# A change to a kernel

A Trainium2 kernel in raw Bass. Each change is traced through the code before it is run; then its result is given, and at the end why.

## The inputs

From the reference program:

~~~python
D_MODEL = 1024
BATCH = 1
SEQ = 256
DEPTH = 1
HEAD_DIM = 64
GRID_W = 64
NA_HEADS = 8
NA_KH = 8
NA_KW = 16
DIL_CONFIGS = ((128, 1), (512, 4), (2048, 16))
DIL_HEADS_PER_GROUP = 4
DIL_HEADS = DIL_HEADS_PER_GROUP * len(DIL_CONFIGS)
DIL_QBLOCK = 64
ROT_DIM = HEAD_DIM // 4
ROPE_THETA = 500000.0
D_FF = -(-8 * D_MODEL // (3 * 256)) * 256
EPS = 1e-6
NEG_INF = -1e30
WA = NA_HEADS * HEAD_DIM
WB = DIL_HEADS * HEAD_DIM
WB_OUT = DIL_HEADS_PER_GROUP * HEAD_DIM
W_IN = 3 * WA + 3 * WB + 2 * D_MODEL
f32 = jnp.float32
DEPTH_2 = 2
D_FF_2 = 2816
CONV_K = 4
SSM_EXPAND = 2
SSM_INNER = SSM_EXPAND * D_MODEL
SSM_HEAD_DIM = 64
SSM_HEADS = SSM_INNER // SSM_HEAD_DIM
SSM_GROUPS = 4
SSM_STATE = 128
SSM_CONV_DIM = SSM_INNER + 2 * SSM_GROUPS * SSM_STATE
SSM_CHUNK = 128
DN_HEADS = 8
DN_HEAD_K = 128
DN_HEAD_V = 128
DN_K_DIM = DN_HEADS * DN_HEAD_K
DN_V_DIM = DN_HEADS * DN_HEAD_V
DN_CONV_DIM = 2 * DN_K_DIM + DN_V_DIM
DN_CHUNK = 64
IN_DIM = sum(IN_SPLIT_SIZES)
def setup_inputs(seed=0):
    out = dict(first_inputs(seed))
    for name, value in second_inputs(seed + 1).items():
        if name != "x":
            out[name + "_2"] = value
    return out
def setup_inputs(seed=0):
    import zlib
    import numpy as np
    out = dict(_drawn_inputs(seed))
    spreads = {}
    factors = {'g_norm1': 8.0,
     'b_gate': 8.0,
     'g_qa': 8.0,
     'g_ka': 8.0,
     'g_qb': 8.0,
     'g_kb': 8.0,
     'rpb': 8.0,
     'ffn1_norm_2': 4.05,
     'ssm_conv_b_2': 3.076,
     'ssm_norm_2': 19.801,
     'dn_norm_2': 30.022,
     'ffn2_norm_2': 5.681,
     'final_norm_2': 8.712,
     'g_norm2': 3.449}
    for name, (base, spread) in spreads.items():
        noise = np.random.default_rng([zlib.crc32(name.encode()), seed]).standard_normal(out[name].shape)
        drawn = base * np.exp(spread * noise) if base else spread * noise
        out[name] = __import__('jax').numpy.asarray(drawn.astype(out[name].dtype))
    for name, factor in factors.items():
        out[name] = (out[name] * factor).astype(out[name].dtype)
    return out
~~~

## The kernel

This version passes the check below. Parts that the changes do not touch are left out, as marked.

~~~python
import concourse.bass as bass
from concourse import mybir
from contextlib import ExitStack
import numpy as np
F32 = mybir.dt.float32
F32R = mybir.dt.float32r
ACT = mybir.ActivationFunctionType
ALU = mybir.AluOpType
AX = mybir.AxisListType
P = 128
S = 256
D = 1024
KT = D // P
HD = 64
# ... lines 15 to 23 left out
NA_HEADS, DIL_SLOTS, DIL_GROUPS = 8, 4, 3
# ... lines 25 to 27 left out
XBC_TILES, QKV_TILES, ZS_TILES, ZD_TILES = 24, 24, 16, 8
CONV_TILES = XBC_TILES + QKV_TILES
# ... lines 30 to 35 left out
PANEL = 2048
RING = 3
PARTS = 2
ROUND = 6
ADA_FIRST, ADA_PANELS = 8, 24
# ... lines 41 to 43 left out
FFN_PANELS = 3 * HID_PAIRS
# ... lines 45 to 47 left out
Q_LAYERS = Q_FFN0 + FFN_PANELS
L_CONV = CONV_TILES // 2
L_ZS, L_ZD, L_GATES = ZS_TILES // 2, ZD_TILES // 2, KT
L_WIDE = L_CONV + L_ZS + L_ZD + L_GATES
L_PROJ, L_WOUT = 12, 4
LQ_FFN1 = 0
LQ_WIDE = LQ_FFN1 + FFN_PANELS
LQ_PROJ = LQ_WIDE + L_WIDE
# ... lines 56 to 64 left out
    at, out = 0, {}
# ... lines 66 to 74 left out
LEVELS = 5
UNITS_DN = 4 * LEVELS
TURNS_DN = 4 + UNITS_DN
# ... lines 78 to 83 left out
PLAIN = range(20, 26)
# ... lines 85 to 89 left out
CONSTS, CONSTS_N = columns([("ident", P), ("cum128", P), ("floor128", P), ("halves", 2), ("ident2", HD), ("pairs", HD),
                            ("levels", LEVELS * HD), ("select", 3 * P)])
ROPES, ROPES_N = columns([("swap", P), ("cos", S), ("sin", S), ("dil", DIL_GROUPS * 2 * S)])
DVE_B1, DVE_LAYER = 256, 512
def build_program(nc, w_stream, ada_stream, x_tok, final_row, pack1, pack2, consts, ropes, na_bias, out_tok):
    with ExitStack() as ctx:
        def sb(name, shape):
            return ctx.enter_context(nc.sbuf_tensor(name, shape, F32))
        def sem(name):
            return ctx.enter_context(nc.semaphore(name))
        ARENA_N = CONV_TILES * S + 10752
        ARENA = sb("ARENA", [P, ARENA_N])
# ... lines 102 to 104 left out
        ring = sb("ring", [P, RING, PANEL])
        H = sb("H", [P, 2, D])
        SQ = sb("SQ", [P, KT * S])
        U = SQ[:, :].rearrange("p (t n) -> p t n", t=KT)
        OUT = SQ[:, :].rearrange("p (t n) -> p t n", t=2)
        def sb_part(name, shape):
            return ctx.enter_context(nc.sbuf_tensor(name, shape, F32R))
        HI, LO = sb_part("HI", [P, PARTS, PANEL]), sb_part("LO", [P, PARTS, PANEL])
        UH, UL = sb_part("UH", [P, KT, S]), sb_part("UL", [P, KT, S])
# ... lines 114 to 117 left out
        CON = sb("CON", [P, CONSTS_N])
# ... lines 119 to 125 left out
        XPAD = sb("XPAD", [P, 2, 2, S + 3])
# ... lines 127 to 139 left out
        BIAS = region(2 * NA_HEADS * S).rearrange("p (m e t n) -> p m e t n", e=2, t=2, n=S)
        ROP = region(ROPES_N)
        SC_AT = taken[0]
        SC = region(2 * 1536).rearrange("p (b n) -> p b n", b=2)
# ... lines 144 to 154 left out
        ADA1 = ARENA[:, 0:ADA_FIRST * PANEL].rearrange("p (b n) -> p b n", b=ADA_FIRST)
# ... lines 156 to 160 left out
        GS = sb("GS", [P, 24])
# ... lines 162 to 205 left out
        bank_pair = [ctx.enter_context(nc.psum_tensor(f"banks{i}", [P, 1024], F32))[:, :].rearrange("p (b n) -> p b n", b=2)
                     for i in range(4)]
        bank = [bank_pair[i // 2][:, i % 2, :] for i in range(8)]
        BLOCKS = [(b, w, j) for j in range(2) for b, w in ((0, 0), (1, 0), (0, 1), (1, 1))]
        def part64(i):
            return slice(HD * i, HD * i + HD)
        def at_block(group, j):
            return slice(P * group + HD * j, P * group + HD * j + HD)
        def inverses(g):
            return TI[:, g, :].rearrange("p (b n) -> p b n", b=2)[:, :, 0:P]
        def inverse_block(b, w, j, g):
            return TI[part64(b ^ w), g, 2 * P * b + HD * j:2 * P * b + HD * j + HD]
        def matrix_block(b, w, j, g):
            return TI[part64(b ^ w), g, 2 * P * b + P + HD * j:2 * P * b + P + HD * j + HD]
        def turned_block(b, w, j, g):
            return TT[part64(b), g, at_block(b ^ w, j)]
# ... lines 222 to 230 stand in the diff
        gu_done, hid_product, hid_turned, hidh_ready = (
# ... lines 232 to 234 left out
        down_done = sem("down_done")
# ... lines 236 to 241 stand in the diff
        out_stored = sem("out_stored")
# ... lines 243 to 245 left out
        rms_ready, nrstd_ready, diag_ready, turned_done, u_ready = (
            sem("rms_ready"), sem("nrstd_ready"), sem("diag_ready"), sem("turned_done"), sem("u_ready"))
        wide_free = sem("wide_free")
# ... lines 249 to 283 left out
        first_ready, turn_done, turn_ready = sem("first_ready"), sem("turn_done"), sem("turn_ready")
        inv_u_done, inv_u_ready, inv_v_done, inv_ready = (
# ... lines 286 to 293 left out
        def con(name):
            return CON[:, CONSTS[name][0]:CONSTS[name][1]]
# ... lines 296 to 301 left out
        def tiles(x, t):
            return x.rearrange("p (t n) -> p t n", t=t)
# ... lines 304 to 309 left out
        FILL_B1_NORM1, FILL_B1_MERGE, FILL_B1_NORM2, FILL_LAYER = 0, 1, 2, 3
        FIRST_BANKS, TURN_BANKS, TURN_BANKS_WOUT = (3, 0, 1, 2), (6, 0, 1, 2), (2, 3, 0, 1)
        DOWNS_B1, DOWNS_LAYER = 2 + 3, 3 + 2 + 3
        block = ctx.enter_context(nc.Block())
        @block.sync
# ... lines 315 to 327 stand in the diff
                    load(r * RING + s, s)
            sp.dma_start(FINAL, final_row).then_inc(final_loaded, 16)
            for j in range(4):
                b, t = j // 2, j % 2
                cols = slice(b * 512, b * 512 + 512)
                sp.wait_ge(out_ready, j + 1)
                sp.dma_start(out_tok[:, t, cols], OUT[:, t, cols]).then_inc(out_stored, 16)
            sp.wait_ge(out_stored, 64)
# ... lines 336 to 349 stand in the diff
                pool.wait_ge(hi_ready, 2 * (q + 1 + panels))
                nc.gpsimd.tensor_tensor(LO[:, q % PARTS, :], ring[:, q % RING, :], HI[:, q % PARTS, :].bitcast(F32),
                                        ALU.subtract).then_inc(lo_ready, 2)
            def split_half(q, h, panels):
                pool.wait_ge(lo_ready, 2 * (q + panels) + h)
                pool.wait_ge(hi_ready, 2 * (q + panels) + h + 1)
                at = slice(h * PANEL // 2, (h + 1) * PANEL // 2)
                nc.gpsimd.tensor_tensor(LO[:, q % PARTS, at], ring[:, q % RING, at], HI[:, q % PARTS, at].bitcast(F32),
                                        ALU.subtract).then_inc(lo_ready, 1)
            split(Q_FFN0 + 1)
            for l in range(LAYERS):
                pool.wait_ge(ul_ready, KT * (FILL_LAYER + 4 * l))
# ... lines 362 to 376 left out
                for g in range(GROUPS):
                    pool.wait_ge(xdt_ready, 8 * l + g + 1)
                    nc.gpsimd.tensor_tensor(tiles(XEND[:, g * 512:(g + 1) * 512], 8),
                                            tiles(XDT[:, 0, g * 512:(g + 1) * 512], 8),
                                            spread(END_A[:, 8 * g:8 * g + 8], HD), ALU.mult).then_inc(xend_ready, 1)
                for i in range(ROW_BUFFERS, 16):
                    pool.wait_ge(seg_ready, 16 * l + i - ROW_BUFFERS + 1)
                    if i - ROW_BUFFERS >= 8:
                        pool.wait_ge(row_exp_ready, 8 * l + i - ROW_BUFFERS - 7)
# ... lines 386 to 396 stand in the diff
                at = slice(h * PANEL // 2, (h + 1) * PANEL // 2)
                return tiles(HI[:, q % PARTS, at], 2), tiles(LO[:, q % PARTS, at], 2)
# ... lines 399 to 403 left out
            def both(parts, f):
                return f(parts[0]), f(parts[1])
            def u_parts(k):
                return UH[:, k, :], UL[:, k, :]
            def turn_rows(n, p, to):
# ... lines 409 to 414 left out
                mm.then_inc(turned_done, 1)
            def scaled_turns(d, banks):
                pe.wait_ge(diag_ready, d + 1)
                for p in range(KT // 2):
# ... lines 419 to 423 left out
                    mm.then_inc(turned_done, 1)
            def rows_product(out, left, right, at, start, stop):
                (lh, ll), (rh, rl) = left, right
# ... lines 427 to 433 stand in the diff
                    both_k = [(k, e) for k in (2 * pair, 2 * pair + 1) for e in range(2)]
                    def part(left, k, e, right, start, stop):
# ... lines 436 to 441 stand in the diff
                        part(low, k, e, UH, start=False, stop=False)
                    pe.wait_ge(ul_ready, KT * fill + 2 * pair + 2)
                    for k, e in both_k:
                        mm = part(high, k, e, UL, start=False, stop=(k == KT - 1))
                return mm
            def wide(w, q, rounds, par, fill=None):
                if fill is not None:
                    src = both(panel(q, rounds), lambda x: tiles(x, KT))
                    pe.wait_ge(wide_free, w + 1)
                    both_tiles((bank[4 + par],), src, fill).then_inc(panel_used, 2)
# ... lines 452 to 459 stand in the diff
                    mm = product(bank[4 + par][:, e * S:(e + 1) * S], both(src, lambda x: x[:, k, e * P:(e + 1) * P]),
                                 u_parts(k), start=(k == 0), stop=(k == KT - 1))
                if e == 1:
                    mm.then_inc(panel_used, 2)
            def plain_half(w, q, rounds, par, e):
                if e == 0:
                    pe.wait_ge(panel_loaded[q % RING], 16 * (q // RING + 1) + 16 * (ROUND // RING) * rounds)
                    pe.wait_ge(wide_free, w + 1)
                src = tiles(ring[:, q % RING, :], KT)
# ... lines 469 to 471 left out
                mm.then_inc(*((panel_used, 2) if e == 0 else (lo_ready, 2)))
# ... lines 473 to 477 left out
                return nc.tensor.matmul(out, column.to_broadcast([P, P]), con("ident"), start=True, stop=True)
            def ffn(f, q0, rounds, fill, turns=None):
# ... lines 480 to 518 left out
                def down(i, q, rr, par, first=False, turning=None):
                    pe.wait_ge(hidden_ready, done + i + 1)
                    for e in range(2):
# ... lines 522 to 529 left out
                        mm.then_inc(panel_used, 1)
                        if e == 0 and turning is not None:
                            turn_hidden(*turning)
                def last_down(i, q, rr, par):
                    pe.wait_ge(hidden_ready, done + i + 1)
                    halves = [half_panel(q, e, rr) for e in range(2)]
                    for b in range(2):
                        for t in range(2):
# ... lines 538 to 541 left out
                            mm.then_inc(*((down_done, 1) if 2 * b + t < 3 else (panel_used, 2)))
# ... lines 543 to 550 left out
                gate_up(10, q0 + 29, rounds, 4)
                down(9, q0 + 31, rounds, 1, turning=(10, 0))
# ... lines 553 to 559 stand in the diff
                    src = tiles(ADA2[:, n % 2, :], KT)
                if n == ADA_FIRST:
                    pe.wait_ge(ada_taken, 1)
                for k in range(KT):
                    group = slice(k % 4 * 32, k % 4 * 32 + 32)
                    mm = nc.tensor.matmul(bank[6][group, 0:S], CPAD[:, k, 31 - n:63 - n], src[:, k, :],
# ... lines 566 to 568 left out
            def ada_columns(batch):
                pe.wait_ge(ada_taken, batch + 1)
                for e in range(2):
                    mm = nc.tensor.matmul(bank[7 - batch][:, 256 + 32 * e:288 + 32 * e], ADA_SUM[:, e * P:(e + 1) * P],
                                          FOLD, start=True, stop=True)
# ... lines 574 to 580 stand in the diff
            ada_columns(0)
            def head_sums(pr):
# ... lines 583 to 590 left out
                    mm = nc.tensor.matmul(bank[0 if first else 7][32 * g:32 * g + 32, 0:S], HALVES[:, 30 - 2 * s:62 - 2 * s],
                                          SQ[:, sq:sq + S], start=(s == 0), stop=(s == (1 if first else 2)))
# ... lines 593 to 598 stand in the diff
                    pe.wait_ge(scored, NA_UNITS)
# ... lines 600 to 616 left out
            def b1_half(q, e):
# ... lines 618 to 620 left out
                src = both(panel(q), lambda x: tiles(x, KT))
# ... lines 622 to 631 left out
            def turn(u):
                if u < NA_UNITS:
                    pe.wait_ge(scaled_ready, u + 1)
                    src, at = SC[:, u % 2, :], (0, S)
                else:
                    d, g = (u - NA_UNITS) // DIL_GROUPS, (u - NA_UNITS) % DIL_GROUPS
                    pe.wait_ge(scaled_ready, NA_UNITS + d + 1)
                    src, at = SC[:, d % 2, :], (g * S, (DIL_GROUPS + g) * S)
# ... lines 640 to 682 left out
            def gate_rows(i, at):
# ... lines 684 to 686 left out
                    pe.wait_ge(gate_rows_ready, 2)
# ... lines 688 to 694 stand in the diff
                head_sums(q - 1)
                ada_rows(ADA_FIRST + q)
# ... lines 697 to 699 left out
            ada_rows(ADA_FIRST + 5)
# ... lines 701 to 758 left out
            for i in range(2):
                src = both(panel(Q_PROJ1 + i), lambda x: tiles(x, 4))
# ... lines 761 to 767 left out
            src = both(panel(Q_PROJ1 + 2), lambda x: tiles(x, 2))
# ... lines 769 to 794 left out
            with pe.Fori(0, LAYERS) as l:
                rounds = l * L_ROUNDS
                fill = FILL_LAYER + 4 * l
                w0 = WIDE0 + L_WIDE * l
# ... lines 799 to 846 left out
                    mm = nc.tensor.transpose(bank[7][:, g * P:(g + 1) * P], CONV[:, B_TILE + g, 0:P], con("ident"))
# ... lines 848 to 898 left out
                        mm = nc.tensor.matmul(bank[banks[g]][:, 0:S], con("ident")[own, 32 * g + c:32 * g + c + 1].to_broadcast([32, P]),
                                              rows[own, :], start=True, stop=True)
# ... lines 901 to 911 left out
                def qk_spread(c):
                    pe.wait_ge(qkr_ready, 2 * l + c // 2 + 1)
                    if c:
                        pe.wait_ge(qk_ready, 4 * l + c)
# ... lines 916 to 924 stand in the diff
                        group_sum((j - 3) // 2)
# ... lines 926 to 969 left out
                def first_turn(g):
# ... lines 971 to 977 left out
                    else:
                        pe.wait_ge(turn_ready, TURNS_DN * l + g - 1)
# ... lines 980 to 984 left out
                    for b, w, j in BLOCKS:
                        e = 2 * w + j
                        mm = nc.tensor.matmul(to[part64(b ^ w), b, P + HD * j:P + HD * j + HD], con("ident")[part64(b), part64(b)],
                                              MT[part64(b), g, e * P + HD * b:e * P + HD * b + HD], start=True, stop=True)
                    for w in range(2):
                        for j in range(2):
                            e = 2 * w + j
# ... lines 992 to 1031 stand in the diff
                                              con("ident")[part64(b ^ w), part64(b ^ w)], start=True, stop=True)
                    mm.then_inc(turn_done, 1)
                def last_u(g):
                    if g == 0:
                        pe.wait_ge(inv_ready, UNITS_DN * (l + 1) - 3)
                        pe.wait_ge(inv_u_ready, UNITS_DN * (l + 1))
                    elif g == 1:
                        pe.wait_ge(inv_ready, UNITS_DN * (l + 1))
# ... lines 1040 to 1047 left out
                def last_v(g):
                    pe.wait_ge(last_u_ready, 4 * l + g + 1)
                    if g < 2:
                        pe.wait_ge(turn_ready, TURNS_DN * (l + 1))
# ... lines 1052 to 1115 left out
                for g in range(4):
# ... lines 1117 to 1128 stand in the diff
                last_u(1)
# ... lines 1130 to 1166 left out
                for c in range(4):
# ... lines 1168 to 1173 left out
                    for half in range(2):
                        src = both(panel(Q_LAYERS + LQ_PROJ + 3 * c + half, rounds), lambda x: tiles(x, KT))
# ... lines 1176 to 1185 left out
                    src = both(panel(Q_LAYERS + LQ_PROJ + 3 * c + 2, rounds), lambda x: tiles(x, KT))
# ... lines 1187 to 1195 left out
        def _(act):
# ... lines 1197 to 1200 left out
            def split_half(q, h, rounds=0):
                act.wait_ge(panel_loaded[q % RING], 16 * (q // RING + 1) + 16 * (ROUND // RING) * rounds)
                if q >= PARTS:
                    act.wait_ge(panel_used, 2 * (q - PARTS + ROUND * rounds) + h + 1)
                at = slice(h * PANEL // 2, (h + 1) * PANEL // 2)
                nc.scalar.activation(HI[:, q % PARTS, at], ring[:, q % RING, at], ACT.Copy).then_inc(hi_ready, 1)
            def split(q, rounds=0):
                split_half(q, 0, rounds)
                split_half(q, 1, rounds)
            def fill_high(counter, before):
                for k in range(KT // 2):
                    act.wait_ge(counter, before(k))
                    nc.scalar.activation(UH[:, 2 * k:2 * k + 2, :], U[:, 2 * k:2 * k + 2, :],
                                         ACT.Copy).then_inc(uh_ready, 2)
# ... lines 1215 to 1295 left out
            load_root()
# ... lines 1297 to 1305 stand in the diff
                                     scale=1.0 / HD).then_inc(hrms_ready, 1)
            def panel_out(q):
                split(q + PARTS)
                kind, i = B1_ORDER[q]
                act.wait_ge(panel_used, 2 * (q + 1))
                if kind == "value":
                    nc.scalar.activation(VT[:, :, i * S:(i + 1) * S], tiles(bank[4 + q % 2][:, :], 2),
                                         ACT.Copy).then_inc(wide_free, 1)
# ... lines 1314 to 1317 left out
                nc.scalar.activation(PROJ[:, at:at + 2, :], tiles(bank[4 + q % 2][:, :], 2), ACT.Copy).then_inc(wide_free, 1)
                if kind == "head":
                    act.wait_ge(wide_free, q + 3)
# ... lines 1321 to 1404 left out
            with act.Fori(0, LAYERS) as l:
                used0 = Q_LAYERS + L_PANELS * l
                rounds = L_ROUNDS * l
                fill = FILL_LAYER + 4 * l
                def ahead(q):
                    split(Q_LAYERS + q + PARTS, rounds)
# ... lines 1411 to 1493 left out
                                         CONV[:, 4 * g:4 * g + 4, :], ACT.Square).then_inc(ysq_ready, 1)
# ... lines 1495 to 1504 stand in the diff
                        act.wait_ge(yg_ready, 8 * l + j - 1)
                    nc.scalar.activation(tiles(ZT[:, j % 2, :], 2), tiles(bank[4 + j % 2][:, :], 2),
                                         ACT.Silu).then_inc(wide_free, 1)
                    if j < SCAN_CONV // 2:
                        for i in range(2):
                            conv_silu(L_CONV - SCAN_CONV + 2 * j + i)
# ... lines 1511 to 1522 left out
                def late_gate(j):
                    q = LQ_WIDE + L_CONV + L_ZS + j
                    ahead(q)
                    act.wait_ge(panel_used, 2 * (used0 + q + 1))
# ... lines 1527 to 1542 left out
                def first_turned(g):
                    act.wait_ge(turn_done, TURNS_DN * l + g + 1)
                    pair = bank_pair[1 if g % 2 == 0 else 3]
# ... lines 1546 to 1655 left out
        def _(dve):
# ... lines 1657 to 1677 left out
            def split_half(q, h, rounds=0):
                dve.wait_ge(hi_ready, 2 * (q + ROUND * rounds) + h + 1)
                at = slice(h * PANEL // 2, (h + 1) * PANEL // 2)
                nc.vector.tensor_tensor(LO[:, q % PARTS, at], ring[:, q % RING, at], HI[:, q % PARTS, at].bitcast(F32),
                                        ALU.subtract).then_inc(lo_ready, 1)
            def split(q, rounds=0):
                dve.wait_ge(hi_ready, 2 * (q + 1 + ROUND * rounds))
                nc.vector.tensor_tensor(LO[:, q % PARTS, :], ring[:, q % RING, :], HI[:, q % PARTS, :].bitcast(F32),
                                        ALU.subtract).then_inc(lo_ready, 2)
# ... lines 1687 to 1700 left out
                    ins = nc.vector.tensor_scalar(DIAG[:, t, :], con("ident"), NRSTD[:, t:t + 1], None, ALU.mult)
# ... lines 1702 to 1718 left out
            def scaled_fill(n, fill, gain, shift=None, banks=TURN_BANKS):
                for p in range(KT // 2):
                    dve.wait_ge(turned_done, 4 * n + p + 1)
                    for e in range(2):
                        k = 2 * p + e
                        nc.vector.tensor_scalar(U[:, k, :], bank[banks[p]][:, e * S:(e + 1) * S], gain[:, k:k + 1],
                                                None if shift is None else shift[:, k:k + 1], ALU.mult,
                                                *(() if shift is None else (ALU.add,))).then_inc(u_ready, 1)
                    if p:
                        fill_low(fill, p - 1)
                fill_low(fill, KT // 2 - 1)
# ... lines 1730 to 1777 left out
            def residual(j, src, scale):
                b, t = j // 2, j % 2
                cols = slice(b * 512, b * 512 + 512)
                if isinstance(scale, float):
                    nc.vector.scalar_tensor_tensor(H[:, t, cols], src, scale, H[:, t, cols],
                                                   ALU.mult, ALU.add).then_inc(residual_ready, 1)
                    return
                need(step(nc.vector.tensor_tensor(RTMP[:, j % 2, :], src, scale[:, cols], ALU.mult)))
                nc.vector.tensor_tensor(H[:, t, cols], H[:, t, cols], RTMP[:, j % 2, :], ALU.add).then_inc(residual_ready, 1)
# ... lines 1787 to 1789 left out
            def ada_take(batch):
                dve.wait_ge(ada_rows_done, (ADA_FIRST, ADA_PANELS)[batch])
                nc.vector.tensor_copy(ADA_SUM[:, :], bank[6][:, 0:S]).then_inc(ada_taken, 1)
            def ada_copy(batch):
                dve.wait_ge(ada_done, batch + 1)
                n = (slice(0, ADA_FIRST), slice(ADA_FIRST, ADA_PANELS))[batch]
                nc.vector.tensor_tensor(mods[:, :, n], tiles(bank[7 - batch][:, 256:320], 2)[:, :, n], b_ada[:, :, n],
                                        ALU.add).then_inc(ada_copied, 1)
# ... lines 1798 to 1818 stand in the diff
                nc.vector.reciprocal(HROOT[:, :], HROOT[:, :]).then_inc(hrstd_ready, 1)
            gains = [GS[:, 16:17]] * 2 + [pk1("g_ka")] * 2 + [GS[:, 17:18]] * 3 + [pk1("g_kb")] * 3
            def head_norm(pr):
                dve.wait_ge(hspread_done, pr // 2 + 1)
                x = PROJ[:, 2 * pr:2 * pr + 2, :]
                nc.vector.scalar_tensor_tensor(x, x, gains[pr], bank_pair[pr % 2][:, :, 0:S],
                                               ALU.mult, ALU.mult).then_inc(hnorm_ready, 1)
            def rotate(pr):
# ... lines 1827 to 1831 left out
                nc.vector.tensor_tensor(x, x, tiles(SQ[:, pr % 4 * 512:pr % 4 * 512 + 512], 2), ALU.add).then_inc(heads_ready, 1)
# ... lines 1833 to 1840 left out
            def na_score(n):
# ... lines 1842 to 1846 left out
                for e in range(2):
                    add = nc.vector.tensor_tensor(SC[:, n % 2, e * S:(e + 1) * S], bank[e][:, 0:S],
# ... lines 1849 to 1852 left out
            def dil_score(d, g):
# ... lines 1854 to 1857 left out
                for e in range(2):
                    at = (e * DIL_GROUPS + g) * S
                    add = nc.vector.tensor_tensor(SC[:, d % 2, at:at + S], bank[e][:, 0:S],
# ... lines 1861 to 1969 left out
            with dve.Fori(0, LAYERS) as l:
# ... lines 1971 to 1974 left out
                fill = FILL_LAYER + 4 * l
                def ahead(q):
                    split(Q_LAYERS + q + PARTS, rounds)
# ... lines 1978 to 2016 left out
                def convolve(j, b):
                    steps = 16 + 192 * l + 8 * j
                    dve.wait_ge(wide_free, WIDE0 + L_WIDE * l + j + 3)
                    for tap in (3, 2, 1, 0):
                        for e2 in range(2):
                            acc, src = conv_out[:, j, e2 * S:(e2 + 1) * S], XPAD[:, b, e2, tap:tap + S]
# ... lines 2023 to 2029 left out
                def convolve_tile(j, b, e2):
# ... lines 2031 to 2033 left out
                    for n, tap in enumerate((2, 1, 0)):
                        src, wt = XPAD[:, b, e2, tap:tap + S], w3[:, j, 4 * e2 + tap:4 * e2 + tap + 1]
# ... lines 2036 to 2072 left out
                def scan_out(m):
# ... lines 2074 to 2076 left out
                    for e2 in range(4):
                        x_ = CONV[:, 4 * g + e2, tok]
                        ins = nc.vector.scalar_tensor_tensor(x_, x_, pk2("ssm_d", 4 * g + e2),
                                                             bank[2 + m % 2][:, e2 * P:(e2 + 1) * P], ALU.mult, ALU.add)
                    ins.then_inc(y_taken, 1)
                for i in range(16):
                    mix(i)
                    if i % 2 == 0 and i >= 2:
                        scan_out(i // 2 - 1)
# ... lines 2086 to 2095 stand in the diff
                    rms = GRMS[:, GROUP_SLOT[g], :]
                    need(step(nc.vector.reciprocal(rms, rms)))
# ... lines 2098 to 2110 left out
                def qk_norm(c):
                    dve.wait_ge(qkb_done, 4 * l + c + 1)
                    for g in range(4):
# ... lines 2114 to 2124 stand in the diff
                    nc.vector.tensor_tensor(x_, x_, tiles(ZT[:, j % 2, :], 2), ALU.mult).then_inc(yg_ready, 1)
                    if j in (3, 5):
# ... lines 2127 to 2129 left out
                ahead(LQ_WIDE + L_CONV + L_ZS - 1)
# ... lines 2131 to 2148 left out
                def first_inverse(g):
# ... lines 2150 to 2159 left out
                    nc.vector.tensor_tensor(x_, each(con("ident2"), 4), x_, ALU.subtract).then_inc(first_ready, 1)
# ... lines 2161 to 2168 left out
                def inverse_masked(n):
                    dve.wait_ge(inv_u_done, UNITS_DN * l + n + 1)
                    if n >= 2:
                        dve.wait_ge(inv_v_done, UNITS_DN * l + n - 1)
                    v = n // 4
                    mask = con("levels")[:, v * HD:(v + 1) * HD]
                    nc.vector.tensor_tensor(UB[:, n % 2, 0:2 * P].rearrange("p (r j n) -> p r j n", r=2, j=2),
                                            bank_pair[0][:, :, 0:P].rearrange("p r (j n) -> p r j n", j=2),
                                            mask.unsqueeze(1).unsqueeze(1).to_broadcast([P, 2, 2, HD]),
                                            ALU.mult).then_inc(inv_u_ready, 1)
                def inverse_update(n):
                    g = n % 4
                    dve.wait_ge(inv_v_done, UNITS_DN * l + n + 1)
                    if n >= 4:
# ... lines 2183 to 2189 stand in the diff
                                            spread(BETA[:, g // 2, 4 * (g % 2):4 * (g % 2) + 4], P), ALU.mult).then_inc(vn_ready, 1)
                def right_side(b):
                    dve.wait_ge(ks_done, 2 * l + b + 1)
                    for e in range(4):
                        at = slice(e * P, (e + 1) * P)
# ... lines 2195 to 2349 left out
    for at in (0, HD):
# ... lines 2351 to 2374 left out
    at = np.where(seen, row_off * (2 * NA_KW - 1) + col_off, flat.shape[1] - 1)
# ... lines 2376 to 2430 left out
~~~

## The check

Each version is built for the chip and then run in the instruction-level simulator with its race detector on. The run must end, and the outputs must be finite and agree with the reference within bounds. A version can fail by a data race, a semaphore race, a deadlock, NaN or inf, wrong values, a read of memory that it has not written, or a refusal by the build. The simulator fills memory that was never written with NaN and refuses most reads of bytes that still belong to an earlier tile. The race detector takes semaphore waits and drains, with what follows from them, as order. Queue order serves between TensorE's matmuls and transposes, except in the row-tile case below; on another engine it does not order a compute instruction's write after an earlier compute instruction's read, whatever the distance. It also counts as data races, when nothing orders them, two engines on one PSUM bank and 32-partition quadrant, reads included; two matmuls from different row tiles of one tiling mode into one bank and quadrant; and two Pool instructions in which different Q7 cores both read or both write the same 16 partitions, the cores being counted from each operand's start partition. A wait on an engine's compute instruction covers its earlier compute instructions. Most reads of SBUF or PSUM bytes last written under another tensor's name are refused, padding included.

## Change 1, to the kernel above

~~~diff
--- before.py
+++ after.py
@@ -222,9 +222,8 @@
         panel_loaded = [sem(f"panel_loaded{i}") for i in range(RING)]
         hi_ready, lo_ready = sem("hi_ready"), sem("lo_ready")
         panel_used = sem("panel_used")
-        early_low = sem("early_low")
         uh_ready, ul_ready = sem("uh_ready"), sem("ul_ready")
-        ada1_loaded = [sem(f"ada1_loaded{i}") for i in range(ADA_FIRST // 2)]
+        ada1_loaded = [sem(f"ada1_loaded{i}") for i in range(ADA_FIRST // 2 + 1)]
         ada2_loaded = [sem(f"ada2_loaded{i}") for i in range(2)]
         ada_rows_done, ada_taken, ada_done, ada_copied = (
             sem("ada_rows_done"), sem("ada_taken"), sem("ada_done"), sem("ada_copied"))
@@ -236,6 +235,7 @@
         oth_ready, otl_ready = sem("oth_ready"), sem("otl_ready")
         branch_hi, branch_lo = sem("branch_hi"), sem("branch_lo")
         x_loaded, pack1_loaded, consts_loaded = sem("x_loaded"), sem("pack1_loaded"), sem("consts_loaded")
+        ident_loaded = sem("ident_loaded")
         bias_loaded = sem("bias_loaded")
         ropes_loaded, pack2_loaded = sem("ropes_loaded"), sem("pack2_loaded")
         fills_done = sem("fills_done")
@@ -315,13 +315,15 @@
         def _(sp):
             sp.dma_start(PK1[:, :], pack1).then_inc(pack1_loaded, 16)
             sp.dma_start(H[:, :, :], x_tok).then_inc(x_loaded, 16)
-            sp.dma_start(CON[:, :], consts).then_inc(consts_loaded, 16)
+            sp.dma_start(con("ident"), consts[:, 0:P]).then_inc(ident_loaded, 16)
             for i in range(ADA_FIRST):
-                sp.dma_start(ADA1[:, i, :], ada_stream[i]).then_inc(ada1_loaded[i // 2], 16)
+                sp.dma_start(ADA1[:, i, :], ada_stream[i]).then_inc(ada1_loaded[max(i // 2, i - 3)], 16)
             def load(q, slot):
                 sp.dma_start(ring[:, slot, :], w_stream[q]).then_inc(panel_loaded[slot], 16)
             for q in range(RING):
                 load(q, q)
+                if q == 1:
+                    sp.dma_start(CON[:, P:CONSTS_N], consts[:, P:CONSTS_N]).then_inc(consts_loaded, 16)
             with sp.Fori(1, N_PANELS // RING) as r:
                 for s in range(RING):
                     sp.wait_ge(lo_ready, 2 * ((r - 1) * RING + s + 1))
@@ -336,14 +338,21 @@
         @block.gpsimd
         def _(pool):
             pool.wait_ge(ada_rows_done, ADA_FIRST)
+            pool.wait_ge(hi_ready, 1)
             for b in range(2):
                 pool.dma_start(ADA2[:, b, :], ada_stream[ADA_FIRST + b]).then_inc(ada2_loaded[b], 16)
-            for b in range(2):
-                pool.dma_start(BIAS[:, 2 * b:2 * b + 2, :, :, :], na_bias[b]).then_inc(bias_loaded, 16)
-            pool.dma_start(ROP, ropes).then_inc(ropes_loaded, 16)
+            for k in range(KT // 2):
+                pool.wait_ge(uh_ready, 2 * k + 2)
+                at = slice(2 * k, 2 * k + 2)
+                nc.gpsimd.tensor_tensor(UL[:, at, :], U[:, at, :], UH[:, at, :].bitcast(F32), ALU.subtract).then_inc(ul_ready, 2)
             for n in range(ADA_FIRST + 2, ADA_PANELS):
                 pool.wait_ge(ada_rows_done, n - 1)
                 pool.dma_start(ADA2[:, n % 2, :], ada_stream[n]).then_inc(ada2_loaded[n % 2], 16)
+                if n in (ADA_FIRST + 2, ADA_FIRST + 3):
+                    b = n - ADA_FIRST - 2
+                    pool.dma_start(BIAS[:, 2 * b:2 * b + 2, :, :, :], na_bias[b]).then_inc(bias_loaded, 16)
+                if n == ADA_FIRST + 5:
+                    pool.dma_start(ROP, ropes).then_inc(ropes_loaded, 16)
             pool.wait_ge(consts_loaded, 16)
             def split(q, panels=0):
                 pool.wait_ge(lo_ready, 2 * (q + panels))
@@ -386,11 +395,8 @@
                     load_rows(i)
         @block.tensor
         def _(pe):
-            def panel(q, rounds=0, early=None):
-                if early is None:
-                    pe.wait_ge(lo_ready, 2 * (q + 1 + ROUND * rounds))
-                else:
-                    pe.wait_ge(early_low, early)
+            def panel(q, rounds=0):
+                pe.wait_ge(lo_ready, 2 * (q + 1 + ROUND * rounds))
                 return HI[:, q % PARTS, :], LO[:, q % PARTS, :]
             def half_panel(q, h, rounds=0):
                 pe.wait_ge(lo_ready, 2 * (q + ROUND * rounds) + h + 1)
@@ -427,7 +433,7 @@
                 nc.tensor.matmul(out, lh[:, at], rh, start=start, stop=False)
                 nc.tensor.matmul(out, lh[:, at], rl, start=False, stop=False)
                 return nc.tensor.matmul(out, ll[:, at], rh, start=False, stop=stop)
-            def both_tiles(outs, src, fill):
+            def both_tiles(outs, src, fill, halves=None):
                 one_bank = len(outs) == 1
                 high, low = src
                 for pair in range(KT // 2):
@@ -436,6 +442,8 @@
                         out = outs[0][:, e * S:(e + 1) * S] if one_bank else outs[e]
                         return nc.tensor.matmul(out, left[:, k, e * P:(e + 1) * P], right[:, k, :], start=start, stop=stop,
                                                 skip_group_check=True)
+                    if halves is not None and pair == 2:
+                        pe.wait_ge(lo_ready, halves + 2)
                     pe.wait_ge(uh_ready, KT * fill + 2 * pair + 2)
                     for k, e in both_k:
                         part(high, k, e, UH, start=(k == 0 and not (one_bank and e)), stop=False)
@@ -452,8 +460,8 @@
                     return
                 for e in range(2):
                     wide_half(w, q, rounds, par, e)
-            def wide_half(w, q, rounds, par, e, early=None):
-                src = both(panel(q, rounds, early), lambda x: tiles(x, KT))
+            def wide_half(w, q, rounds, par, e):
+                src = both(panel(q, rounds), lambda x: tiles(x, KT))
                 if e == 0:
                     pe.wait_ge(wide_free, w + 1)
                 for k in range(KT):
@@ -553,7 +561,7 @@
                 last_down(10, q0 + 32, rounds, 0)
             def ada_rows(n):
                 if n < ADA_FIRST:
-                    pe.wait_ge(ada1_loaded[n // 2], 32)
+                    pe.wait_ge(ada1_loaded[max(n // 2, n - 3)], 32 if n < ADA_FIRST - 2 else 16)
                     src = tiles(ADA1[:, n, :], KT)
                 else:
                     pe.wait_ge(ada2_loaded[n % 2], 16 * ((n - ADA_FIRST) // 2 + 1))
@@ -574,7 +582,7 @@
                 mm.then_inc(ada_done, 1)
             pe.wait_ge(fills_done, 1)
             pe.wait_ge(c_ready, 1)
-            pe.wait_ge(consts_loaded, 16)
+            pe.wait_ge(ident_loaded, 16)
             scaled_turns(0, FIRST_BANKS)
             for n in range(ADA_FIRST):
                 ada_rows(n)
@@ -593,6 +601,7 @@
                 mm.then_inc(hss_ready, 1)
             def head_spread(c):
                 if c == 0:
+                    pe.wait_ge(consts_loaded, 16)
                     pe.wait_ge(hrstd_ready, 1)
                 elif c == 2:
                     pe.wait_ge(hrstd_ready, 2)
@@ -688,7 +697,9 @@
                 for j in range(KT):
                     mm = spread_tokens(bank[6 + j // 4][:, j % 4 * P:(j % 4 + 1) * P], MOD[:, at + j:at + j + 1])
                 mm.then_inc(gate_rows_done, 1)
-            wide(0, 0, 0, 0, FILL_B1_NORM1)
+            pe.wait_ge(lo_ready, 1)
+            pe.wait_ge(wide_free, 1)
+            both_tiles((bank[4],), (tiles(HI[:, 0, :], KT), tiles(LO[:, 0, :], KT)), FILL_B1_NORM1, 0).then_inc(panel_used, 2)
             ada_rows(ADA_FIRST)
             for q in range(1, 5):
                 b1_panel(q)
@@ -916,9 +927,7 @@
                     spread_rows(c, QROOT[:, c // 2, :], Q_BANKS).then_inc(qkb_done, 1)
                 for j in range(L_ZS):
                     if L_CONV + j not in PLAIN:
-                        for e in range(2):
-                            wide_half(w0 + L_CONV + j, Q_LAYERS + LQ_WIDE + L_CONV + j, rounds, j % 2, e,
-                                      l + 1 if L_CONV + j == PLAIN[-1] + 1 else None)
+                        wide(w0 + L_CONV + j, Q_LAYERS + LQ_WIDE + L_CONV + j, rounds, j % 2)
                     if 4 <= j:
                         qk_spread(j - 4)
                     if j % 2 == 1 and j >= 3:
@@ -992,40 +1001,42 @@
                             mm = nc.tensor.matmul(to[part64(w), 0, 2 * P + HD * j:2 * P + HD * j + HD], con("ident")[part64(0), part64(0)],
                                                   MT[part64(0), g, e * P + HD:e * P + P], start=True, stop=True)
                     mm.then_inc(turn_done, 1)
-                def inverse_u(n):
+                def inverse_u(n, r=0):
                     g = n % 4
                     if n < 4:
                         pe.wait_ge(turn_ready, TURNS_DN * l + g + 1)
                     else:
-                        pe.wait_ge(inv_ready, UNITS_DN * l + n - 3)
+                        pe.wait_ge(inv_ready, UNITS_DN * l + 4 * r + n - 3)
                     if n == 0:
                         pe.wait_ge(v_taken, 4 * l + 3)
                         pe.wait_ge(k_taken, 2 * l + 1)
                     else:
-                        pe.wait_ge(inv_u_ready, UNITS_DN * l + n)
+                        pe.wait_ge(inv_u_ready, UNITS_DN * l + 4 * r + n)
                     pe.nop(nofuse=True)
                     for b, w, j in BLOCKS:
                         mm = nc.tensor.matmul(bank_pair[0][part64(b), b ^ w, HD * j:HD * j + HD], matrix_block(b, w, j, g),
                                               inverse_block(b, w, j, g), start=True, stop=True)
                     mm.then_inc(inv_u_done, 1)
-                def inverse_v(n):
+                def inverse_v(n, r=0):
                     g = n % 4
-                    pe.wait_ge(inv_u_ready, UNITS_DN * l + n + 1)
-                    if n >= 4:
-                        pe.wait_ge(turn_ready, TURNS_DN * l + n + 1)
+                    pe.wait_ge(inv_u_ready, UNITS_DN * l + 4 * r + n + 1)
+                    if n >= 2:
+                        pe.wait_ge(turn_ready, TURNS_DN * l + 4 * r + n + 1)
                     if n == 0:
+                        pe.wait_ge(wide_free, 2 + w0 + L_CONV + L_ZS + 4)
+                    elif n == 1:
                         pe.wait_ge(turn_ready, TURNS_DN * l + 3)
                     else:
-                        pe.wait_ge(inv_ready, UNITS_DN * l + n)
+                        pe.wait_ge(inv_ready, UNITS_DN * l + 4 * r + n - 1)
                     pe.nop(nofuse=True)
                     for b, w, j in BLOCKS:
-                        mm = nc.tensor.matmul(bank_pair[1][part64(b ^ w), b, HD * j:HD * j + HD], turned_block(b, w, j, g),
+                        mm = nc.tensor.matmul(bank_pair[2 - n % 2][part64(b ^ w), b, HD * j:HD * j + HD], turned_block(b, w, j, g),
                                               UB[part64(b), n % 2, at_block(b ^ w, j)], start=True, stop=True)
                     mm.then_inc(inv_v_done, 1)
-                def inverse_turn(n):
+                def inverse_turn(n, r=0):
                     g = n % 4
-                    pe.wait_ge(inv_ready, UNITS_DN * l + n + 1)
-                    pe.wait_ge(turn_ready, TURNS_DN * l + n + 4)
+                    pe.wait_ge(inv_ready, UNITS_DN * l + 4 * r + n + 1)
+                    pe.wait_ge(turn_ready, TURNS_DN * l + 4 * r + n + 4)
                     pe.nop(nofuse=True)
                     for b, w, j in BLOCKS:
                         mm = nc.tensor.matmul(bank_pair[3][part64(b), b ^ w, HD * j:HD * j + HD], inverse_block(b, w, j, g),
@@ -1117,12 +1128,20 @@
                     first_turn(g)
                 inverse_u(0)
                 inverse_u(1)
-                for n in range(UNITS_DN):
+                inverse_v(0)
+                inverse_u(2)
+                inverse_v(1)
+                inverse_u(3)
+                inverse_turn(0)
+                with pe.Fori(0, LEVELS - 1) as r:
+                    for n in range(2, 6):
+                        inverse_v(n, r)
+                        inverse_u(n + 2, r)
+                        inverse_turn(n - 1, r)
+                for n in range(UNITS_DN - 2, UNITS_DN):
                     inverse_v(n)
-                    if n + 2 < UNITS_DN:
-                        inverse_u(n + 2)
-                    if n:
-                        inverse_turn(n - 1)
+                    inverse_turn(n - 1)
+                pe.wait_ge(inv_ready, UNITS_DN * (l + 1) - 1)
                 late_wide(L_ZD, 0)
                 inverse_turn(UNITS_DN - 1)
                 last_u(0)
@@ -1297,9 +1316,17 @@
             for j in range(4):
                 square(0, j)
             root(0)
-            split(0)
-            split(1)
-            fill_high(u_ready, lambda k: 2 * k + 2)
+            def first_high(k):
+                act.wait_ge(u_ready, 2 * k + 2)
+                nc.scalar.activation(UH[:, 2 * k:2 * k + 2, :], U[:, 2 * k:2 * k + 2, :], ACT.Copy).then_inc(uh_ready, 2)
+            split_half(0, 0)
+            first_high(0)
+            split_half(0, 1)
+            first_high(1)
+            first_high(2)
+            split_half(1, 0)
+            first_high(3)
+            split_half(1, 1)
             def head_root(i):
                 act.wait_ge(hss_ready, (NA_PAIRS, HEAD_PAIRS)[i])
                 nc.scalar.activation(HROOT[:, :], bank[7 * i][:, 0:S], ACT.Sqrt, bias=EPST[:, :],
@@ -1495,10 +1522,9 @@
                 def qk_root(i):
                     act.wait_ge(qkss_done, 2 * l + i + 1)
                     nc.scalar.activation(QROOT[:, i, :], bank[6 + i][:, 0:S], ACT.Sqrt, bias=EPST[:, :]).then_inc(qkrms_ready, 1)
-                ahead(LQ_WIDE + L_CONV)
                 act.wait_ge(y_taken, 8 * l + 8)
                 for j in range(L_ZS):
-                    if 1 <= j < L_ZS - 1:
+                    if j < L_ZS - 1:
                         ahead(LQ_WIDE + L_CONV + j)
                     act.wait_ge(lo_ready if L_CONV + j in PLAIN else panel_used, 2 * (used0 + LQ_WIDE + L_CONV + j + 1))
                     if j >= 2:
@@ -1798,21 +1824,29 @@
                 dve.wait_ge(ada_copied, batch + 1)
             sum_squares(0)
             reciprocal_rms(0)
-            dve.wait_ge(consts_loaded, 16)
+            dve.wait_ge(ident_loaded, 16)
             diagonals(0)
             ident4 = tiles(con("ident"), 4)
             need(step(nc.vector.tensor_tensor(FOLD, ident4[:, 0, :], ident4[:, 1, :], ALU.add)))
             need(step(nc.vector.tensor_tensor(FOLD, FOLD, ident4[:, 2, :], ALU.add)))
             need(step(nc.vector.tensor_tensor(FOLD, FOLD, ident4[:, 3, :], ALU.add)))
             ada_take(0)
-            split(0)
             shift1, scale1, gate1, shift2, scale2, gate2 = [MOD[:, 8 * i:8 * i + 8] for i in range(6)]
             ada_copy(0)
             step(nc.vector.scalar_tensor_tensor(GS[:, 0:8], scale1, 1.0, pk1("g1", 0, 8), ALU.add, ALU.mult))
             step(nc.vector.tensor_scalar(GS[:, 16:17], pk1("g_qa"), HD ** -0.5, None, ALU.mult))
             need(step(nc.vector.tensor_scalar(GS[:, 17:18], pk1("g_qb"), HD ** -0.5, None, ALU.mult)))
-            scaled_fill(0, FILL_B1_NORM1, GS[:, 0:8], shift1, FIRST_BANKS)
-            split(1)
+            for p in range(KT // 2):
+                dve.wait_ge(turned_done, p + 1)
+                for k in (2 * p, 2 * p + 1):
+                    at = k % 2 * S
+                    nc.vector.tensor_scalar(U[:, k, :], bank[FIRST_BANKS[p]][:, at:at + S], GS[:, k:k + 1], shift1[:, k:k + 1],
+                                            ALU.mult, ALU.add).then_inc(u_ready, 1)
+                if p in (0, 2):
+                    split_half(0, p // 2)
+            split_half(1, 0)
+            split_half(1, 1)
+            dve.wait_ge(consts_loaded, 16)
             nc.vector.tensor_copy(HALVES[:, 30:32], con("halves")).then_inc(halves_ready, 1)
             def head_reciprocal(i):
                 dve.wait_ge(hrms_ready, i + 1)
@@ -2086,10 +2120,6 @@
                     for p, at in enumerate((-2,) + SCAN_SLOTS):
                         if 4 <= i - at <= 5:
                             convolve_tile(L_CONV - SCAN_CONV + p, p % 2, i - at - 4)
-                q26 = Q_LAYERS + LQ_WIDE + PLAIN[-1] + 1
-                dve.wait_ge(hi_ready, 2 * (q26 + 1 + ROUND * rounds))
-                nc.vector.tensor_tensor(LO[:, q26 % PARTS, :], ring[:, q26 % RING, :], HI[:, q26 % PARTS, :].bitcast(F32),
-                                        ALU.subtract).then_inc(early_low, 1)
                 scan_out(7)
                 def group_norm(g):
                     dve.wait_ge(yrms_ready, 4 * l + g + 1)
@@ -2114,11 +2144,9 @@
                         x_ = QKV[:, 4 * c + g, :]
                         ins = nc.vector.tensor_tensor(x_, x_, bank[Q_BANKS[g]][:, 0:S], ALU.mult)
                     ins.then_inc(qk_ready, 1)
-                dve.wait_ge(early_low, l + 1)
-                dve.wait_ge(lo_ready, 2 * (q26 + ROUND * rounds))
-                dve.sem_inc(lo_ready, 2)
+                dve.wait_ge(lo_ready, 2 * (Q_LAYERS + LQ_WIDE + PLAIN[-1] + 1 + ROUND * rounds))
                 for j in range(L_ZS):
-                    if 1 <= j < L_ZS - 1:
+                    if j < L_ZS - 1:
                         ahead(LQ_WIDE + L_CONV + j)
                     dve.wait_ge(wide_free, 2 + WIDE0 + L_WIDE * l + L_CONV + j + 1)
                     x_ = CONV[:, 2 * j:2 * j + 2, :]
@@ -2183,7 +2211,7 @@
                         dve.wait_ge(inv_ready, UNITS_DN * l + n - 3)
                     if n >= UNITS_DN - 4:
                         nc.vector.memset(tiles(TT[part64(1), g, :], 4)[:, :, part64(0)], 0.0)
-                    nc.vector.tensor_tensor(inverses(g), inverses(g), bank_pair[1][:, :, 0:P], ALU.subtract).then_inc(inv_ready, 1)
+                    nc.vector.tensor_tensor(inverses(g), inverses(g), bank_pair[2 - n % 2][:, :, 0:P], ALU.subtract).then_inc(inv_ready, 1)
                 def new_values(g):
                     dve.wait_ge(vn_done, 4 * l + g + 1)
                     nc.vector.tensor_tensor(tiles(VN[:, g, :], 4), tiles(bank[g][:, :], 4),
~~~

### Trace

1. Hunks in order.
   - Semaphores: `early_low` goes, `ada1_loaded` grows to 5, `ident_loaded` is new.
   - SP: CON is loaded as two column ranges, and the ADA1 semaphores are reindexed.
   - Pool: waits on `hi_ready`, computes UL for fill 0, and issues the BIAS and ROP DMAs later.
   - PE: `panel` and `wide_half` lose `early`; `both_tiles` gains `halves`; ident and consts waits are split; the first panel is waited on by halves; z panels use `wide`.
   - PE inverse: an `r` loop, with v alternating between pairs 2 and 1.
   - ACT: first splits and highs interleave; `ahead(LQ_WIDE + L_CONV)` moves into the loop.
   - DVE: fill 0 without low parts, early split of panel 26 removed, update reads the alternating pair.

2. ADA1 indices. `max(i // 2, i - 3)` gives 0,0,1,1,2,2,3,4 for i=0..7. PE waits 32 for n<6, and 16 for n=6 and 7. Each semaphore's total equals its waited value, so no partial count is accepted.

3. CON. "ident" is columns 0:128. The rest is `CON[:, P:CONSTS_N]` under `consts_loaded`, so the two DMAs are disjoint. Could something read "halves" or "pairs" too early? DVE waits `consts_loaded` directly before copying "halves", PE waits at `head_spread(0)`, and Pool waits before its splits. DIAG, FOLD and the turns need only ident. ACT constant reads, if any, are on left-out lines.

4. Pool UL for fill 0. It waits `uh_ready` 2,4,6,8 and increments `ul_ready` by 2 each time, for a total of 8 = KT, which the removed DVE low fill supplied. ACT's high copy waited `u_ready` 2k+2, so U is ordered through ACT. The operands are SBUF, start at partition 0 and have the same form as Pool's LO subtraction, so Q7 cores keep their own partitions.

   Could U, which is SQ, be overwritten while Pool still reads it? PE's first panel waits `ul_ready` up to 8 before its `panel_used`, and `panel_out(0)` on ACT waits `panel_used` 2. Later head squares and fills descend from that.

5. Start-up cycle check. ACT order: half (0,0), high 0, half (0,1), highs 1 and 2, half (1,0), high 3, half (1,1).
   - DVE writes U 0,1 and then waits `hi_ready` 1, which needs only the loaded panel.
   - After p=2 it waits 2. ACT needs `u_ready` 2 for high 0, and 6 is available.
   - After p=3 it waits 3 (ACT needs `u_ready` 6), then 4 (ACT needs 8). All are available.
   - Pool waits `ada_rows_done` 8 and `hi_ready` 1, both independent of it.

   No circle forms. The removed DVE `split(0)` carried a wait on `hi_ready` 2, but DVE's U writes are fed by turns and GS, which keep their own waits.

6. First product. PE waits `lo_ready` 1 for columns 0:1024, which are k=0..3, or pairs 0 and 1. At pair 2 it waits `lo_ready` 2. Half 1 is k=4..7. `wide_free` 1 and bank 4 match `wide(0,...)`. The `panel_used` increment stays 2.

7. BIAS and ROP. BIAS is issued after n=10 and 11 (`ada_rows_done` 9 and 10), ROP after n=13 (12). PE reaches row 11 at q=3, before spreads and scores, so no score or rotation is needed for those rows. ADA1, the possible alias, was finished at 8. ADA2 slot reuse still waits n-1.

8. Panel 26. PLAIN is 20..25, so PE itself adds to `lo_ready` for 24 and 25. DVE waits 2*(base+26), so all PE increments have landed. Then j=0 performs `ahead(24)`, which splits 26, and j=6 splits 32. The line after the loop splits 33. ACT likewise covers 26..32 in the loop. Could ACT's move behind `y_taken` block DVE? DVE no longer waits on `hi_ready` for 26 before `scan_out(7)`, so its eighth `y_taken` comes without ACT's split. PE's plain panels read the ring directly. ACT's `panel_used` wait still protects HI and LO slots.

9. Inverse loop. Prologue: u0,u1,v0,u2,v1,u3,t0. For r=0, n=2: v2,u4,t1. For r=3, n=5: v17,u19,t16. The tail is v18,t17,v19,t18. That is the old order. Parity and n%4 are unchanged by 4r. Examples for l=0: u19 is n=7, r=3, so `inv_ready` 16 and `inv_u_ready` 19; both equal the old values. v10 (n=2, r=2) waits `turn_ready` 11, which is 4 first turns plus units 0..6, so unit 6's TT is ready. The new waits of 3 and 4 for n=2 and 3 are met by first turns.

10. PSUM pairs. Even v uses banks 4,5, odd v uses banks 2,3, and DVE's `2 - n % 2` agrees. v(n) waits `inv_ready` n-1, so update n-2 has read that pair. v(1) waits `turn_ready` 3, which covers ACT's pair 1 reads for g=0 and 2. UB reuse waits on `inv_v_done` n-1. ACT overwrites TT only after turn(n), which follows update(n) and so v(n).

11. Banks 4,5 at both ends. v(0) waits `wide_free` 2+w0+36. DVE's count for panel w is 2+w+1, so this is the release of w0+35, the last of L_ZD=4 panels. Could that release sit behind inverse work on ACT? `late_wide(L_ZD, 0)`, the next panel, comes after v19, consistent with the four zd panels coming earlier; ACT's placement is on left-out lines. At the end, PE waits `inv_ready` 20(l+1)-1, so update 18 has read banks 4,5 before `late_wide` writes. Update 19 reads pair 1. `last_u(0)` follows turn(19), which waited for all 20.

12. DVE updates. An update needs only `inv_v_done` n+1; v(n) needs update n-2 and masked n. Masked n needs v(n-2) and u(n), both issued before v(n). No cycle appears, and turn(n-1) trails correctly.

13. Weighing. No printed line yields a fault. The riskiest access is v(0) into banks 4,5, closed by the `wide_free` wait; its remaining exposure is unseen ACT order or another tenant of those banks. Next is Pool's read of U, closed by `ul_ready` through PE. The expectation is a clean run with correct values.

Verdict before the run: it passes the check (chance of passing: 83 in 100).

### Result

The version passed the check. It also gave the right result on a Trainium2 chip.

## Why change 1 passed

A near version failed with a semaphore race:

~~~text
SemaphoreRace: PE (I-323) waits for semaphore $111 ada1_loaded3 >= 32, which can be met by SP (I-69) (incremented it to 32) and also by SP (I-70) (incremented it to 48): on hardware the wait may pass after either.
~~~

From that version to this one:

~~~diff
--- before.py
+++ after.py
@@ -318,5 +318,5 @@
             sp.dma_start(con("ident"), consts[:, 0:P]).then_inc(ident_loaded, 16)
             for i in range(ADA_FIRST):
-                sp.dma_start(ADA1[:, i, :], ada_stream[i]).then_inc(ada1_loaded[min(i // 2, i - 3)], 16)
+                sp.dma_start(ADA1[:, i, :], ada_stream[i]).then_inc(ada1_loaded[max(i // 2, i - 3)], 16)
             def load(q, slot):
                 sp.dma_start(ring[:, slot, :], w_stream[q]).then_inc(panel_loaded[slot], 16)
@@ -562,5 +562,5 @@
             def ada_rows(n):
                 if n < ADA_FIRST:
-                    pe.wait_ge(ada1_loaded[min(n // 2, n - 3)], 32 if n < ADA_FIRST - 2 else 16)
+                    pe.wait_ge(ada1_loaded[max(n // 2, n - 3)], 32 if n < ADA_FIRST - 2 else 16)
                     src = tiles(ADA1[:, n, :], KT)
                 else:
~~~

The eight ADA1 panels are where counting could most easily slip, because the producer and the consumer must pick the same semaphore and the waited value must be its full total. `max(i // 2, i - 3)` gives 0, 0, 1, 1, 2, 2, 3, 4. Semaphores 0 to 2 therefore end at 32, and 3 and 4 at 16. PE uses the same expression and waits for `32 if n < ADA_FIRST - 2 else 16`, so every wait asks for all that its semaphore ever receives.

The near version wrote `min` on both sides. That gives -3, -2, -1, 0, 1, 2, 3, 3, and in a list of five the negative indices name semaphores 2, 3 and 4. `ada1_loaded3` then receives panels 1, 6 and 7 and ends at 48. PE's wait for 32 at row 1 can be met as panel 6 brings it to 32 or as panel 7 brings it to 48, which is the message; likely I-69 and I-70 are those two DMAs. The deciding rule is the message's: a wait that an increment it did not count can also meet is a race, unless that increment is ordered after the wait or after the increments that the wait counted; nothing orders these DMAs so. The Trainium skill's page on DMA gives the reason: DMAs in flight that share a semaphore can fill the count before one has fully landed.

The inverse chain holds by `inv_ready` and by `wide_free` before banks 4 and 5.

The trace in hindsight. The forecast was right. Step 2 decided the place that the near version broke: it listed the indices 0,0,1,1,2,2,3,4 and matched each total to its wait, and the recount agrees. Steps 9 to 11 recount too: `turn_ready` 11 for v10, `inv_ready` 16 for u19, and `wide_free` w0+38 for v(0).

One clause is false: step 12 says that an update needs only `inv_v_done` n+1, but from n=4 on the printed `inverse_update` also waits for `inv_ready` n-3. DVE's own update n-4 supplies that count, so the step's conclusion that there is no cycle is unaffected. Steps 3, 7 and 11 rested partly on left-out lines: constant reads on ACT, the first uses of BIAS and ROP, and ACT's order and other uses of banks 4 and 5. The pass settles these for the simulator, and the chip run gave the right result.

To carry over. When DMA completions are regrouped over a list of semaphores by an index expression, tabulate the index for every trip, negative values included, and check that each wait equals the full total of its semaphore, or that each increment it does not count is ordered after the wait or after the increments it counts.
